# A change to a kernel

A Trainium2 kernel in raw Bass for eight cores. Each change is traced through the code before it is run; then its result is given, and at the end why.

## The inputs

From the reference program:

~~~python
D_MODEL = 1024
BATCH = 1
SEQ = 1024
DEPTH = 1
DEC_BATCH = 1
DEC_SEQ = 512
PAST_LEN = 128
GRID_W = 64
HEAD_DIM = 64
ATTN_HEADS = 8
ATTN_KV_HEADS = 2
ATTN_GROUP = ATTN_HEADS // ATTN_KV_HEADS
ATTN_WIDTH = ATTN_HEADS * HEAD_DIM
KV_WIDTH = ATTN_KV_HEADS * HEAD_DIM
Q_BLOCK = 128
ROPE_THETA = 10000.0
RWKV_HEADS = 8
RWKV_HEAD = 64
RWKV_WIDTH = RWKV_HEADS * RWKV_HEAD
DECAY_LORA = 64
AAA_LORA = 64
GATE_LORA = 128
N_DIR = 2
LNX_EPS = 64e-5
N_BRANCH = 2
D_FF = ((-(-8 * D_MODEL // 3) + 255) // 256) * 256
NORM_EPS = 1e-6
OFF_Q = 0
OFF_K = OFF_Q + ATTN_WIDTH
OFF_V = OFF_K + KV_WIDTH
OFF_R = OFF_V + KV_WIDTH
OFF_RK = OFF_R + RWKV_WIDTH
OFF_RV = OFF_RK + RWKV_WIDTH
OFF_WD = OFF_RV + RWKV_WIDTH
OFF_AD = OFF_WD + N_DIR * DECAY_LORA
OFF_GD = OFF_AD + N_DIR * AAA_LORA
OFF_GATE = OFF_GD + GATE_LORA
IN_COLS = OFF_GATE + N_BRANCH * D_MODEL
SHIFT_COLS = OFF_GATE - OFF_R
kernel_name = "hybrid_axial_gqa_rwkv7_bidir_encoder"
_drawn_inputs = setup_inputs
def setup_inputs(seed: int = 0) -> dict:
    key = jax.random.key(seed)
    ks = jax.random.split(key, 32)
    nrm = lambda k, shape, s: jax.random.normal(k, shape, jnp.float32) * s
    gain = lambda k, shape: 1.0 + 0.05 * jax.random.normal(k, shape, jnp.float32)
    L = DEPTH
    return {
        "x_prompt": nrm(ks[0], (BATCH, SEQ, D_MODEL), 1.0),
        "x_sample": nrm(ks[1], (DEC_BATCH, DEC_SEQ, D_MODEL), 1.0),
        "ln_mix_pre": gain(ks[2], (L, D_MODEL)),
        "ln_mix_post": gain(ks[3], (L, D_MODEL)),
        "ln_ffn_pre": gain(ks[4], (L, D_MODEL)),
        "ln_ffn_post": gain(ks[5], (L, D_MODEL)),
        "w_in": nrm(ks[6], (L, D_MODEL, IN_COLS), D_MODEL ** -0.5),
        "q_gain": gain(ks[7], (L, HEAD_DIM)),
        "k_gain": gain(ks[8], (L, HEAD_DIM)),
        "shift_mu": jax.random.uniform(ks[9], (L, SHIFT_COLS), jnp.float32),
        "w0": jax.random.uniform(ks[10], (L, N_DIR, RWKV_WIDTH), jnp.float32, -6.0, 0.0),
        "w_up": nrm(ks[11], (L, N_DIR, DECAY_LORA, RWKV_WIDTH), 0.5 * DECAY_LORA ** -0.5),
        "a0": nrm(ks[12], (L, N_DIR, RWKV_WIDTH), 0.2),
        "a_up": nrm(ks[13], (L, N_DIR, AAA_LORA, RWKV_WIDTH), 0.2 * AAA_LORA ** -0.5),
        "g_up": nrm(ks[14], (L, GATE_LORA, RWKV_WIDTH), GATE_LORA ** -0.5),
        "k_k": 0.85 + nrm(ks[15], (L, RWKV_WIDTH), 0.05),
        "k_a": gain(ks[16], (L, RWKV_WIDTH)),
        "r_k": nrm(ks[17], (L, RWKV_HEADS, RWKV_HEAD), 0.1),
        "lnx_w": gain(ks[18], (L, RWKV_WIDTH)),
        "lnx_b": nrm(ks[19], (L, RWKV_WIDTH), 0.01),
        "w_branch": nrm(ks[20], (L, N_BRANCH, ATTN_WIDTH, D_MODEL), ATTN_WIDTH ** -0.5),
        "w_out": nrm(ks[21], (L, D_MODEL, D_MODEL), D_MODEL ** -0.5),
        "w_ffn_in": nrm(ks[22], (L, D_MODEL, 2 * D_FF), D_MODEL ** -0.5),
        "w_ffn_out": nrm(ks[23], (L, D_FF, D_MODEL), D_FF ** -0.5),
    }
def setup_inputs(seed=0):
    import zlib
    import numpy as np
    out = dict(_drawn_inputs(seed))
    spreads = {}
    factors = {'q_gain': 8.0, 'k_gain': 8.0, 'w_up': 2.75, 'lnx_b': 26.205, 'k_k': 3.248, 'lnx_w': 3.169}
    for name, (base, spread) in spreads.items():
        noise = np.random.default_rng([zlib.crc32(name.encode()), seed]).standard_normal(out[name].shape)
        drawn = base * np.exp(spread * noise) if base else spread * noise
        out[name] = __import__('jax').numpy.asarray(drawn.astype(out[name].dtype))
    for name, factor in factors.items():
        out[name] = (out[name] * factor).astype(out[name].dtype)
    return out
~~~

## The kernel

This version passes the check below. Parts that the changes do not touch are left out, as marked.

~~~python
from contextlib import ExitStack
import numpy as np
import concourse.bass as bass
from concourse import mybir
F32 = mybir.dt.float32
F32R = mybir.dt.float32r
ALU = mybir.AluOpType
ACT = mybir.ActivationFunctionType
AX = mybir.AxisListType
P = 128
CORES = 8
D = 1024
KD = D // P
N_PROMPT, N_SAMPLE = 1024, 512
TB = 256
# ... lines 16 to 21 left out
SLOTS_PRE = PRE // P
NCH = N // P
HD = 64
# ... lines 25 to 45 left out
class Arena:
    def __init__(self, nc, ctx, tag):
        self.nc, self.ctx, self.tag = nc, ctx, tag
    def sb(self, name, shape, dt=F32):
        return self.ctx.enter_context(self.nc.sbuf_tensor(f"{self.tag}_{name}", list(shape), dt))
    def ps(self, name, shape=(P, 512), dt=F32):
        return self.ctx.enter_context(self.nc.psum_tensor(f"{self.tag}_{name}", list(shape), dt))
def product(pe, out, w, x, kt, start=True, stop=True):
    for k in range(kt):
        for part, (a, b) in enumerate(((0, 0), (1, 0), (0, 1))):
# ... lines 56 to 58 left out
class Steps:
    def __init__(self, sem, rounds):
        self.sem, self.at, self.ends, n = sem, {}, [], 0
        self.order = []
        for r, names in enumerate(rounds):
            for name in names:
                n += 1
                self.at[r, name] = n
                self.order.append((r, name))
            self.ends.append(n)
        self.next = 0
    def value(self, rnd, name):
        return self.at[rnd, name]
    def whole(self, rounds):
        return self.ends[rounds - 1]
    def done(self, ins, rnd, name):
        assert self.order[self.next] == (rnd, name), ((rnd, name), self.order[self.next])
        self.next += 1
        ins.then_inc(self.sem, 1)
# ... lines 78 to 82 left out
    def __init__(self, a, spare):
        self.spare = spare
        self.pre = spare[:, 0:PAIRS * 3 * PRE].rearrange("p (a c n) -> p a c n", a=PAIRS, c=3)
        self.vt = a.sb("vt", [P, PAIRS, NCH, P])
        self.keep = a.sb("keep", [P, PAIRS, SLOTS_PRE - 1])
        self.left, self.right = a.sb("left", [P, PAIRS, NPRE]), a.sb("right", [P, PAIRS])
        self.mid, self.end = (a.sb(m, [P, PAIRS, 2, CB]) for m in ("mido", "endo"))
        self.between = a.sb("between", [P, PAIRS, 2])
    def add_own(self, a):
        self.own = a.sb("x_own", [P, PAIRS, 4, 2, TB])
class Constants:
    def __init__(self, a):
        self.par, self.sel = a.sb("par", [P, NPAR, PAIRS]), a.sb("sel", [P, NSEL])
        self.hs, self.id, self.ones = (a.sb(m, [P, P]) for m in ("hs", "id", "ones"))
        self.ln = [a.sb(name, [P, KD]) for name in self.NORMS]
        self.rkh, self.ka1 = a.sb("rkh", [P, PAIRS]), a.sb("ka1", [P, PAIRS])
        self.rstd_own = a.nc.dram_tensor("rstd_own", [P, TB], F32, kind="Internal").ap()
    def load(self, sp, at, const_in):
# ... lines 101 to 106 left out
class Preparation:
    def __init__(self, engines, sync_start, finished, PR, work):
        self.sync, self.pool, self.act, self.dve, self.pe = engines
        self.sync_start, self.finished, self.PR, self.work = sync_start, finished, PR, work
PIECES = 14
def preparation(a, sem, kind, const, scaled, at, uT, wd_s, ad_s, gd_s, lora_ready, stored, bonus_s=None, gt_s=None, lent=None):
# ... lines 113 to 133 left out
    PR = lent["PR"] if OWN else a.ps("PR", [P, 1024])
# ... lines 135 to 148 left out
    def load(sp, u, tile, block, loaded):
# ... lines 150 to 179 left out
    def act_piece(act, u, piece):
        p = u
        done = lambda ins, name: act_prep.done(ins, u, name)
# ... lines 183 to 185 left out
        one = TB if OWN else PRE
        def sigmoids(tile, base, off):
            for b in range(parts):
                ins = act.activation(tile[:, b * TB:(b + 1) * TB], PR[:, off + b * TB:off + (b + 1) * TB],
# ... lines 190 to 193 left out
                act.wait_ge(dve_prep.sem, dve_prep.value(u - 1, "before"))
# ... lines 195 to 217 left out
        if piece == 8:
            dve_did("before")
            if OWN:
                for name, tile, srcs in (("er", er_s, ((cum_s, -C), (sig_s, C))),
# ... lines 222 to 225 left out
                    for d, (src, scale) in enumerate(srcs):
                        t = slice(d * TB, (d + 1) * TB)
                        ins = act.activation(tile[:, t], src[:, t], ACT.Exp, scale=scale)
# ... lines 229 to 253 left out
    def dve_piece(dve, u, piece):
        p = u
        done = lambda ins, name: dve_prep.done(ins, u, name)
        mine = lambda name: dve.wait_ge(dve_prep.sem, dve_prep.value(u, name))
# ... lines 258 to 261 left out
        one = TB if OWN else PRE
# ... lines 263 to 280 left out
        if piece == 2:
            act_did("sig")
            for c in range(w // P):
                t = slice(c * P, (c + 1) * P)
                ins = dve.tensor_tensor_scan(cum_s[:, t], ones_s[:, :], sig_s[:, t], 0.0, ALU.mult, ALU.add)
# ... lines 286 to 314 left out
            done(dve.tensor_tensor(sig_s[:, 0:w], cum_s[:, 0:w], sig_s[:, 0:w], ALU.subtract), "before")
# ... lines 316 to 345 left out
        done = lambda ins, name: pe_prep.done(ins, u, name)
# ... lines 347 to 353 left out
        one = TB if OWN else PRE
# ... lines 355 to 393 left out
class Rope:
    def __init__(self, a, sem, const, scaled, at, uT, k_att, bank):
        self.const, self.at, self.uT, self.bank = const, at, uT, bank
        room = scaled.spare[:, 2 * 3 * PRE:4 * 3 * PRE]
        pair3 = 3 * PRE
        self.q_s, self.o, self.cos, self.sin = (room[:, i:i + N] for i in (0, N, pair3, pair3 + N))
        self.swap = room[:, pair3 + 2 * N:pair3 + 2 * N + P]
        self.x, self.kept = (k_att, self.q_s), (B_K, B_Q[0])
        self.rms, self.gains, self.eps = a.sb("rms", [P, CB * NB * 2]), a.sb("gains", [P, GROUPS]), a.sb("eps", [P, 1])
        (self.consts_in, self.eps_set, self.tables_in, self.squares, self.sums, self.roots, self.inverted, self.spread, self.turned,
         self.normed, self.with_cos, self.with_sin, self.swapped, self.added, self.stored) = (sem(m) for m in (
             "consts_in", "eps_set", "tables_in", "squares", "sums", "roots", "inverted", "spread", "turned", "normed", "with_cos",
             "with_sin", "swapped", "added", "stored"))
# ... lines 407 to 483 left out
def project(nc, const, uT, scaled, wd_s, ad_s, k_att, br_s, gt_s, at):
    ctx = ExitStack()
    with ctx:
        a = Arena(nc, ctx, "pr")
        sem = lambda name: ctx.enter_context(nc.semaphore("pr_" + name))
# ... lines 489 to 550 left out
        def walk(begin, end, piece, step):
            for n, (b, g) in enumerate(PRODUCTS):
                begin(b, g)
                if n:
                    end(*PRODUCTS[n - 1])
                for what in ROPE.get(n, ()):
                    step(*what)
                u, beside = divmod(n - START, BESIDE)
                for i in range(PIECES):
                    if 0 <= u < PAIRS and AFTER[i] == beside:
                        piece(u, i)
            end(*PRODUCTS[-1])
        def nothing(*_):
            pass
        with nc.Block() as block:
            @block.sync
            def _(sp):
                def load(b):
# ... lines 569 to 571 left out
                def begin(b, g):
# ... lines 573 to 601 left out
            def _(pool):
                def end(b, g):
                    if g == NB - 1:
# ... lines 605 to 608 left out
                        pool.tensor_tensor(t_s[:, first(b):NB, :], u[:, :, 0:TB], u[:, :, 2:HALO], ALU.add).then_inc(neighbours, 1)
# ... lines 610 to 618 left out
            def _(act):
# ... lines 620 to 624 left out
                def begin(b, g):
# ... lines 626 to 656 left out
            def _(dve):
# ... lines 658 to 663 left out
                def begin(b, g):
                    if g == first(b) and b + 1 < NB_IN:
                        split(b + 1)
                def end(b, g):
# ... lines 668 to 676 left out
                    if g == NB - 1:
# ... lines 678 to 680 left out
                        dve.scalar_tensor_tensor(out=z, in0=t_s[:, first(b):NB, :], scalar=muh[:, b:b + 1], in1=z,
                                                 op0=ALU.mult, op1=ALU.add).then_inc(mixed, 1)
# ... lines 683 to 700 left out
                dve.tensor_scalar(const.ka1[:, :], const.par[:, K_A, :], -1.0, 1.0, ALU.mult, ALU.add).then_inc(par_ready, 1)
# ... lines 702 to 711 left out
            def _(pe):
# ... lines 713 to 721 left out
                def begin(b, g):
# ... lines 723 to 735 left out
def attend_and_prepare(nc, const, first_tiles, banks, begin, scaled, br_s, gt_s, wd_s, ad_s, k_att, uT, at):
    ctx = ExitStack()
    with ctx:
        a = Arena(nc, ctx, "at")
        sem = lambda name: ctx.enter_context(nc.semaphore("at_" + name))
# ... lines 741 to 754 left out
        after = 3 * TB + P
# ... lines 756 to 764 left out
        own = preparation(Arena(nc, ctx, "po"), lambda name: ctx.enter_context(nc.semaphore("po_" + name)), "own",
# ... lines 766 to 790 left out
        def walk(prep, attend, start):
            work = [(u, piece) for u in range(PAIRS) for piece in range(PIECES)]
            done = 0
            for i, step in enumerate(ATTEND):
                attend(*step)
                while done < len(work) and done < (i - NORMED) * len(work) / (PREPARED - NORMED):
                    prep(*work[done])
                    done += 1
                for s in BEGIN.get(step, ()):
                    start(*s)
        def start(eng, function):
            def run(what, r, n):
                if (what, r, n) == Begin.FRONTS[0][0]:
                    own.finished(eng)
                function(eng, what, r, n)
            return run
        with nc.Block() as block:
            @block.sync
            def _(sp):
# ... lines 810 to 819 left out
                        sp.dma_start(gd_s[:, :], uT[B_GD][:, PRE:N]).then_inc(lora_in, 16)
                sp.dma_start(vals_s[:, :], uT[B_V]).then_inc(vals_in, 16)
                begin.load(sp)
                walk(lambda u, i: own.sync(sp, u, i), lambda *_: None, start(sp, begin.sync))
            @block.gpsimd
# ... lines 825 to 831 stand in the diff
                    if what == "parts":
                        if u:
                            act.wait_ge(shifted, u * NI)
                        act.wait_ge(heads_in[u], 48)
                        for tile, hi in ((kx[u], k_hi), (qx[u], q_hi)):
# ... lines 837 to 848 left out
                walk(lambda u, i: own.act(act, u, i), attend, lambda *_: None)
            @block.vector
            def _(dve):
                def attend(what, u, *i):
                    if what == "parts" and u == 0:
                        dve.wait_ge(rows_in, 32)
                        for tile, rows, scale in ((q_hi, qu_s, 1.0), (k_hi, ku_s, 1.0), (q_lo, qu_s, 0.0), (k_lo, ku_s, 0.0)):
                            ins = dve.tensor_scalar(tile[HD:P, :], rows[HD:P, :], scale, None, ALU.mult)
                        ins.then_inc(rows_set, 1)
                    if what == "values":
                        for t in (2 * u, 2 * u + 1):
                            dve.wait_ge(v_turned, t + 1)
                            for h in U2:
                                ins = dve.tensor_copy(va[h][:, t, 0:HD], bank(third, t % 2)[:, h * HD:(h + 1) * HD])
                            ins.then_inc(va_ready, 1)
# ... lines 864 to 881 left out
                    if what == "normal":
# ... lines 883 to 889 left out
                        for j in range(TG // TB):
                            h = u * GH + g * (TG // TB) + j
                            cols = slice(j * TB, (j + 1) * TB)
                            ins = dve.tensor_tensor(br_s[h % 2 * HD:h % 2 * HD + HD, h // 2, :], bank(third, g)[0:HD, cols],
                                                    rec[:, cols], ALU.mult)
                        ins.then_inc(norm_step, 1)
# ... lines 896 to 948 left out
BLOCK = 16
NBLK = P // BLOCK
SOLVED = 2 * 4 * NBLK
# ... lines 952 to 955 left out
class First:
    def __init__(self, a):
        self.causal = a.sb("causal", [P, 2, 2, P])
        self.same, self.eye = a.sb("same", [P, HD]), a.sb("eye", [SOLVED, BLOCK * BLOCK])
        self.slots = a.sb("abk", [P, FIRST_SLOTS * 16 * P])
        part = lambda i, n: self.slots[:, i * 8 * P:(i + n) * 8 * P]
        self.qu, self.ku, self.vals, self.small, self.sq_up, self.work = (
            part(0, 1), part(1, 1), part(2, 1), part(3, 1), part(4, 1), part(5, 3))
        self.UL = a.sb("UL", [2 * SOLVED, BLOCK, BLOCK])
        self.Zb, self.prod = (a.sb(m, [SOLVED, BLOCK, BLOCK]) for m in ("Zb", "prod"))
        self.Zc = [a.sb(f"Zc{i}", [P, 4, BLOCK]) for i in range(2)]
# ... lines 967 to 969 left out
        return dict(tiles, work=self.work, PR=banks)
class Begin:
    FRONTS = [[("front", 0, n) for n in range(FRONT - 1)], [("front", 1, n) for n in range(FRONT - 1)],
              [("front", 2, n) for n in range(FRONT - 1)], [("front", 3, n) for n in range(FRONT - 1)]]
# ... lines 974 to 981 stand in the diff
    PP = PAIRS // 2
    ROUNDS = [("pre", pp, s) for pp in range(PP) for s in range(SLOTS_PRE)]
    ROUNDS += [("own", p, i) for p in range(PAIRS) for i in range(CB)]
    NR = len(ROUNDS)
    NM = NR // 2
    own = lambda r: ROUNDS[r][0] == "own"
# ... lines 988 to 1000 left out
    causal_s, same_s, eye_s = first.causal, first.same, first.eye
    SL, SZ = AHEAD + 3, 4
# ... lines 1003 to 1006 left out
    U_s, L_s = first.UL[0:SOLVED, :, :], first.UL[SOLVED:2 * SOLVED, :, :]
    Zb_s, prod_s, Zc_s = first.Zb, first.prod, first.Zc
    Zt_s = prod_s
# ... lines 1010 to 1013 left out
    def x(r, d, name, q=slice(0, P)):
        i = chunk(r, d)[0]
        cols = slice(i * P, (i + 1) * P)
        if own(r):
            return scaled.own[q, pair_of(r, d), "arbk".index(name), d, cols]
        return scaled.pre[q, pair_of(r, d), "abk".index(name), cols]
    TABLES = 16 * 4
    tables_in, masks_in, zeroed, entered, fetched = (
        sem(m) for m in ("tables_in", "masks_in", "zeroed", "entered", "fetched"))
    rounds = lambda pre, own_: [own_ if own(r) else pre for r in range(NR)]
    same = lambda names: [names] * NR
    quad = lambda d, h: slice((2 * d + h) * HD, (2 * d + h + 1) * HD)
    def corner(r, d, h):
        return quad(0 if own(r) else d, h)
    pe_front = Steps(sem("pe_front"), rounds(["head0", "head1"], ["head0_0", "head1_0", "head0_1", "head1_1"]))
    dve_front = Steps(sem("dve_front"), rounds(["head0", "head1"], ["head0_0", "head1_0", "head0_1", "head1_1"]))
# ... lines 1030 to 1036 stand in the diff
    a_out, blocks_in, z_out, z_in = (sem(n) for n in ("a_out", "blocks_in", "z_out", "z_in"))
    z_outs = lambda m: 16 * sum(2 if own_pair(i) else 1 for i in range(m))
    END = LEVELS - 1
    z_zeroed = sem("z_zeroed")
    first_own = lambda r: own(r) and not own(r - SZ)
    zeroed_for = lambda r: SZ + r - PP * SLOTS_PRE + 1
    pairs = lambda names: [names] * NM
    pe_level = Steps(sem("pe_level"), pairs([
        *(f"{m}{n}_{i}" for n in range(END) for m in ("T", "X", "Z") for i in R2),
        *(f"{m}{END}_{i}" for m in ("T", "Z") for i in R2)]))
    corners = lambda m: D2 if own_pair(m) else (0,)
    dve_level = Steps(sem("dve_level"), [[
        *(f"{m}{n}_{i}" for n in range(END) for m in ("T", "X") for i in R2),
        *(f"T{END}_{i}" for i in R2), *(f"Z{END}_{i}{d}" for i in R2 for d in corners(m))] for m in range(NM)])
    act_level = Steps(sem("act_level"), pairs([
        *(f"Z{n}_{i}" for n in range(END - 1) for i in R2), *(f"Z{END - 1}_{i}{h}" for i in R2 for h in range(2))]))
    pe_scan = Steps(sem("pe_scan"), same([f"{m}_{d}" for m in ("p", "u", "ys") for d in D2]))
# ... lines 1054 to 1056 left out
    dve_scan = Steps(sem("dve_scan"), [
        [f"{'y' if own(r) else 'take'}_{d}" for d in D2 if own(r) or taken(r)] for r in range(NR)])
    act_scan = Steps(sem("act_scan"), [
# ... lines 1060 to 1065 left out
    def walk(front, solve, turn, level, scan):
        for _, r, n in Begin.LATER:
            front(r, n)
        for r in range(2):
            for what in ("bk", "X"):
                turn(r, what)
        for m in range(NM):
            for i, (n, part) in enumerate(PARTS):
                level(m, n, part)
                if m:
                    for rr, step in SCANS[i]:
                        scan(2 * m - 2 + rr, step)
                if m + 1 < NM and i < len(STEPS):
                    solve(m + 1, i)
                for rr, step in FRONTS[i]:
                    if 2 * m + AHEAD + rr < NR:
                        front(2 * m + AHEAD + rr, step)
            for r in (2 * m + 2, 2 * m + 3):
                for what in ("bk", "X"):
                    if r < NR:
                        turn(r, what)
        for rr in range(2):
            for step in range(SCAN):
                scan(NR - 2 + rr, step)
    def nothing(*_):
        pass
    def place(m, d, rr, h):
        at = ((2 * d + rr) * 2 + h) * NBLK
        return slice(at, at + NBLK)
    def send_front(sp, r, n):
        if n == FRONT - 1:
            m, rr = r // 2, r % 2
            sp.wait_ge(dve_front.sem, dve_front.value(r, last_of(r, 1)))
# ... lines 1099 to 1105 stand in the diff
            for d in D2:
                tile = L_s if own(r) and d else U_s
                for h in range(2):
                    sp.dma_start(tile[place(m, d, rr, h), :, :], by_block[:, :, 2 * d + h, 0:BLOCK])\
# ... lines 1110 to 1116 stand in the diff
                    sp.dma_start(blocks_z[m, d].rearrange("r h b n -> (r h b) n"),
                                 tile[q, :, :].rearrange("p j i -> p (j i)")).then_inc(z_out, 16)
            else:
                sp.dma_start(blocks_z[m].rearrange("d r h b n -> (d r h b) n"),
                             Zb_s[:, :, :].rearrange("p j i -> p (j i)")).then_inc(z_out, 16)
            if m:
                sp.wait_ge(pool_turn.sem, pool_turn.whole(2 * m))
            sp.wait_ge(z_out, z_outs(m + 1))
            for rr in range(2):
                for d in D2:
                    src = blocks_z[m, d, rr].rearrange("h b (j i) -> (b j) h i", i=BLOCK)
                    sp.dma_start(Zc_s[rr][:, 2 * d:2 * d + 2, :], src).then_inc(z_in, 16)
    def mask_front(dve, r, n):
        tile = abk_s[r % SL]
        if n == 0 and r == 0:
            dve.wait_ge(masks_in, 16 * 4)
        if n == 0 and r >= SL:
            dve.wait_ge(pe_scan.sem, pe_scan.whole(r - SL + 1))
            dve.wait_ge(a_out, 16 * (r - SL + 1))
        if own(r) and n in (1, 3):
            d = n // 2
            mask = causal_s[:, d, :, :].unsqueeze(1).broadcast_to([P, 2, 2, P])
            for h in range(2):
                name = f"head{h}_{d}"
                dve.wait_ge(pe_front.sem, pe_front.value(r, name))
                dve_front.done(dve.tensor_tensor(
                    tile[:, :, d, :].rearrange("p m (a h n) -> p m a h n", a=2, h=2)[:, :, :, h, :],
                    FR[h][:, :].rearrange("p (m a n) -> p m a n", m=2, a=2), mask, ALU.mult), r, name)
        if not own(r) and n == 1:
            mask = causal_s[:, 0, 0:1, :].unsqueeze(1).broadcast_to([P, 2, 2, P])
            for h in range(2):
                name = f"head{h}"
                dve.wait_ge(pe_front.sem, pe_front.value(r, name))
# ... lines 1150 to 1167 stand in the diff
            if j > 1:
# ... lines 1169 to 1181 stand in the diff
                pe.wait_ge(act_turn.sem, act_turn.value(r - AHEAD + 1, ("X", "bk")[h]))
            elif r:
                pe.wait_ge(dve_front.sem, dve_front.value(r - 1, last_of(r - 1, h)))
        def products(of, moving, suffix):
            last = len(of) - 1
            for i, (d, name) in enumerate(of):
                for h in range(2):
                    q = half(h)
                    cols = moving(d, q)
                    w = FR[h].shape[1] // len(of)
                    mm = pe.matmul(FR[h][:, i * w:(i + 1) * w], x(r, d, name, q), cols, start=True, stop=True)
                    if i == last:
                        pe_front.done(mm, r, f"head{h}{suffix}")
        if own(r) and n in (1, 3):
# ... lines 1196 to 1206 left out
            products([(d, m) for m in "bk" for d in D2], lambda d, q: x(r, d, "a", q), "")
    def load_masks(sp):
        for tile, src in ((causal_s[:], at["causal"].rearrange("d a p n -> p d a n")), (eye_s[:], at["eye"]),
                          *((same_s[half(h), :], at["same_block"][half(h), half(h)]) for h in range(2))):
# ... lines 1211 to 1217 stand in the diff
            a = Arena(nc, stage, "rw")
            level_s = a.sb("level", [P, 2, END, HD])
            abk_s.extend(a.sb(f"abk{s}", [P, 2, 2, 4 * P]) for s in range(FIRST_SLOTS, SL))
            bk_s = [a.sb(f"bk{s}", [P, 2, 2, P]) for s in range(SZ)]
            Z = [a.sb(f"Z{s}", [P, 2, 2, P]) for s in range(SZ)]
# ... lines 1223 to 1227 left out
            SN = [a.ps(f"SN{i}") for i in D2]
# ... lines 1229 to 1231 left out
            S = lambda r, d: S_own[:, pair_of(r, d), d, :] if own(r) else S_pre[:, d, :]
            with nc.Block() as block:
                @block.sync
                def _(sp):
# ... lines 1236 to 1239 left out
                    def scan(r, n):
                        if r == FETCH_AT and n == 0:
                            sp.wait_ge(pe_scan.sem, pe_scan.whole(PP * SLOTS_PRE))
                            fetch_end(sp, fetched)
                            sp.dma_start(spare_parts(scaled.spare)[3][1], const.rstd_own).then_inc(fetched, 16)
                    walk(lambda r, n: send_front(sp, r, n), lambda m, part: send_solution(sp, m, part), nothing, nothing, scan)
                    sp.wait_ge(fetched, 16 * (2 + FETCHED))
                @block.gpsimd
                def _(pool):
                    def turn(r, what):
                        if what == "X":
                            pool.wait_ge(z_in, 4 * 16 * (r // 2 + 1))
                            if r >= SZ:
                                pool.wait_ge(pe_level.sem, pe_level.whole((r - SZ) // 2 + 1))
                            pool_turn.done(pool.tensor_tensor(
                                ZB[r % SZ][:, :].rearrange("p (c b i) -> p c b i", c=4, i=BLOCK),
                                Zc_s[r % 2][:, :, :].unsqueeze(2).broadcast_to([P, 4, HD // BLOCK, BLOCK]),
                                same_s[:, :].rearrange("p (b i) -> p b i", i=BLOCK).unsqueeze(1)
                                .broadcast_to([P, 4, HD // BLOCK, BLOCK]), ALU.mult), r, "Z")
# ... lines 1259 to 1267 stand in the diff
                        if what == "bk":
                            if r >= SZ:
                                act.wait_ge(pe_scan.sem, pe_scan.value(r - SZ, "ys_1"))
                            act.wait_ge(pe_turn.sem, pe_turn.value(r, "bk"))
                            act_turn.done(act.activation(bk_s[r % SZ][:, :, :, :].rearrange("p a b n -> p (a b n)"),
                                                         FR[1][:, :], ACT.Copy), r, "bk")
                        if what == "X":
                            if r >= SZ:
                                act.wait_ge(dve_level.sem, dve_level.whole((r - SZ) // 2 + 1))
                            act.wait_ge(pe_turn.sem, pe_turn.value(r, "X"))
                            act_turn.done(act.activation(X[r % SZ][:, :], FR[0][:, 0:4 * HD], ACT.Copy), r, "X")
                    def level(m, n, part):
                        if part == "Z":
                            for i in R2:
                                r = 2 * m + i
                                act.wait_ge(pe_level.sem, pe_level.value(m, f"Z{n}_{i}"))
                                if n < END - 1:
                                    act_level.done(act.activation(ZB[r % SZ][:, :], Z_ps[i], ACT.Copy), m, f"Z{n}_{i}")
                                else:
                                    if m == 0 and i == 0:
                                        act.wait_ge(z_zeroed, SZ)
# ... lines 1289 to 1294 left out
                    def scan(r, n):
                        for d in D2:
# ... lines 1297 to 1302 left out
                            if n == 4 and goes_on(r):
                                p, s = pair_of(r, d), step_of(r)
                                act.wait_ge(pe_scan.sem, pe_scan.value(r, f"ys_{d}"))
                                for h in range(2):
                                    q = half(h)
                                    scale = scaled.between[q, p, d:d + 1] if own(r) else scaled.keep[q, p, s:s + 1]
                                    ins = act.activation(S(r, d)[q, q], SN[d][q, q], ACT.Copy, scale=scale)
# ... lines 1310 to 1312 left out
                def _(dve):
                    def front(r, n):
                        mask_front(dve, r, n)
                        if ("front", r, n) == Begin.LATER[0]:
                            for tile in (S_pre, S_own, y_s):
                                ins = dve.memset(tile[:], 0.0)
                            ins.then_inc(zeroed, 1)
                            dve.wait_ge(zeroed, 1)
                    def level(m, n, part):
                        for i in R2:
                            r = 2 * m + i
                            first, second = quarters(r, 0)
                            if part in ("T", "X"):
                                dve.wait_ge(pe_level.sem, pe_level.value(m, f"{part}{n}_{i}"))
# ... lines 1327 to 1336 left out
                            if part == "T" and n == END:
                                q, cols = (slice(0, P), slice(0, 2 * HD)) if own(r) else (second, slice(0, 4 * HD))
                                dve_level.done(dve.tensor_copy(T[i][q, cols], T_ps[i][q, cols]), m, f"T{n}_{i}")
                            if part == "end":
                                dve.wait_ge(pe_level.sem, pe_level.value(m, f"Z{n}_{i}"))
# ... lines 1342 to 1349 left out
                    def scan(r, n):
                        if n == 0 and own(r) and step_of(r) == 0:
                            p = pair_of(r, 0)
                            dve.wait_ge(dve_scan.sem, dve_scan.whole(PP * SLOTS_PRE))
# ... lines 1354 to 1356 left out
                        for d in D2:
                            if n == 5 and own(r):
# ... lines 1359 to 1362 left out
                                dve_scan.done(dve.tensor_tensor(y, SN[d][:, 3 * P:4 * P], y, ALU.add), r, f"y_{d}")
                            if n == 5 and taken(r):
# ... lines 1365 to 1368 left out
                                for h in range(2):
                                    q = half(h)
                                    ins = dve.scalar_tensor_tensor(
                                        out=S_own[q, p, 0, q], in0=SN[d][q, q], scalar=scaled.left[q, p, k:k + 1],
                                        in1=S_own[q, p, 0, q], op0=ALU.mult, op1=ALU.add)
# ... lines 1374 to 1380 stand in the diff
                        last = min(r + AHEAD - 1, NR - 1)
                        if r % 2:
                            pe.wait_ge(act_turn.sem, act_turn.value(r - 1, what))
                        elif what == "bk":
                            pe.wait_ge(dve_front.sem, dve_front.value(last, last_of(last, 1)))
# ... lines 1386 to 1391 left out
                        if what == "X":
                            pe.wait_ge(pool_turn.sem, pool_turn.value(r, "Z"))
# ... lines 1394 to 1398 left out
                    def level(m, n, part):
# ... lines 1400 to 1402 left out
                        for i in R2:
                            r = 2 * m + i
                            xs, zb, z, t = X[r % SZ], ZB[r % SZ], Z[r % SZ], T[i]
                            if part == "T":
                                if n == 0:
                                    pe.wait_ge(act_turn.sem, act_turn.value(r, "X"))
                                    if m:
                                        pe.wait_ge(dve_level.sem, dve_level.whole(m))
# ... lines 1411 to 1423 left out
                            if part == "X":
                                if n:
                                    pe.wait_ge(act_level.sem, act_level.value(m, f"Z{n - 1}_{i}"))
# ... lines 1427 to 1436 left out
                            if part == "end":
                                dve_did(f"T{n}_{i}")
                                for h in range(2):
                                    pe.wait_ge(act_level.sem, act_level.value(m, f"Z{n - 1}_{i}{h}"))
# ... lines 1441 to 1446 left out
                    def scan(r, n):
                        done = lambda ins, name: pe_scan.done(ins, r, name)
                        act_did = lambda name: pe.wait_ge(act_scan.sem, act_scan.value(r, name))
                        for d in D2:
# ... lines 1451 to 1453 left out
                            if n == 0:
                                if r == 0:
                                    pe.wait_ge(zeroed, 1)
                                if r:
                                    pe.wait_ge(dve_scan.sem, dve_scan.whole(r))
                                    pe.wait_ge(act_scan.sem, act_scan.whole(r))
# ... lines 1460 to 1467 left out
                            if n == 1:
                                if d == 0:
                                    pe.wait_ge(dve_level.sem, dve_level.whole(r // 2 + 1))
                                act_did(f"p_{d}")
                                if d and first_own(r):
                                    pe.wait_ge(z_zeroed, zeroed_for(r))
# ... lines 1474 to 1504 left out
    at = 2 * KD * TB
# ... lines 1506 to 1513 left out
def finish(nc, yT, br_s, y_s, gt_s, spare, weights, const):
    ctx = ExitStack()
    with ctx:
        a = Arena(nc, ctx, "fi")
        sem = lambda name: ctx.enter_context(nc.semaphore("fi_" + name))
# ... lines 1519 to 1551 left out
        TURN = a.ps("turn")[:, 0:T]
# ... lines 1553 to 1560 left out
        stat, y_squares, y_stds, turned, mixed, br_ready = (
            sem(n) for n in ("stat", "y_squares", "y_stds", "turned", "mixed", "br_ready"))
# ... lines 1563 to 1578 left out
        with nc.Block() as block:
# ... lines 1580 to 1593 left out
            def _(pool):
                for n in range(2):
                    for k in range(POOL_ADDS if n else KD):
                        pool.wait_ge(scaled, KD * n + k + 1)
                        pool.tensor_tensor(x_s[:, k, :], x_s[:, k, :], m_s[:, k, :], ALU.add).then_inc(added, 1)
# ... lines 1599 to 1656 left out
            def _(dve):
# ... lines 1658 to 1661 left out
                def centre_y():
                    dve.tensor_reduce(mean[:, :], y, AX.X, ALU.add).then_inc(stat, 1)
# ... lines 1664 to 1676 left out
                def branch(b):
                    dve.wait_ge(turned, b + 1)
                    o = br_s[:, KW + b, :]
                    dve.scalar_tensor_tensor(out=o, in0=TURN, scalar=par_s[:, LN_W, b:b + 1],
                                             in1=o, op0=ALU.mult, op1=ALU.add).then_inc(mixed, 1)
                    dve.wait_ge(mixed, b + 1)
                    ins = dve.scalar_tensor_tensor(out=o, in0=o, scalar=par_s[:, LN_B, b:b + 1],
                                                   in1=gt_s[:, b, :], op0=ALU.add, op1=ALU.mult)
                    if b == KW - 1:
                        ins.then_inc(br_ready, 1)
# ... lines 1687 to 1701 left out
                def gather(n, k):
                    dve.wait_ge(squares, n * (KD + 1) + k + 1)
                    if k:
                        if k > 1:
                            dve.wait_ge(gathered, n * KD + k - 1)
                        dve.tensor_tensor(sq_s[:, 0, :], sq_s[:, 0, :], sq_s[:, k, :], ALU.add).then_inc(gathered, 1)
                def gather_x2():
                    dve.wait_ge(squares, KD + 1)
                    for i, half in enumerate((KD // 2, KD // 4, KD // 8)):
                        if i:
                            dve.wait_ge(halved, i)
                        ins = dve.tensor_tensor(sq_s[:, 0:half, :], sq_s[:, 0:half, :], sq_s[:, half:2 * half, :], ALU.add)
                        ins.then_inc(halved if half > 1 else gathered, 1)
# ... lines 1715 to 1730 left out
                for j in range(JOBS):
# ... lines 1732 to 1747 left out
                    if kind == "branch":
# ... lines 1749 to 1752 left out
                        for b, tile in enumerate((p_s, q_s)):
                            ins = dve.tensor_tensor(tile[k % 2][:, :], ga_s[:, b, k, :], branch_ps(k, b), ALU.mult)
# ... lines 1755 to 1799 left out
            def _(pe):
# ... lines 1801 to 1805 left out
                for j in range(JOBS):
                    kind, k, i, kt = kind_of(j)
                    whi, wlo = w_hi[j % RING], w_lo[j % RING]
                    def part(out, w0, n, xs, x0=0, **flags):
# ... lines 1810 to 1876 left out
class Share:
    def __init__(self, core):
        self.prompt = core < NB
        self.n = N_PROMPT if self.prompt else N_SAMPLE
        n_blocks = self.n // TB
        self.block = core if self.prompt else (core - NB) % n_blocks
        before = [(b, False) for b in range(self.block)]
        after = [(b, True) for b in range(n_blocks - 1, self.block, -1)]
        empty = [None] * (NPRE - len(before) - len(after))
        self.prefix = empty + before + after
        self.turn = len(empty) + len(before) - 1 if before else None
        self.has_after = bool(after)
# ... lines 1889 to 1973 left out
    for core in range(CORES):
# ... lines 1975 to 1979 left out
        own = dict(core_constants(share))
# ... lines 1981 to 1987 left out
def build(nc, shapes):
    at = {n: nc.dram_tensor(n, shape, F32, kind="ExternalInput").ap() for n, shape in shapes.items()}
    yT = nc.dram_tensor("yT", (P, KD, TB), F32, kind="ExternalOutput").ap()
    uT = nc.dram_tensor("uT", [NB_IN, P, N], F32, kind="Internal").ap()
    rounds = PAIRS // 2 * SLOTS_PRE + PAIRS * CB
    blocks_a = nc.dram_tensor("blocks_a", [rounds, NBLK * (BLOCK * 4 * P + BLOCK)], F32, kind="Internal").ap()
    blocks_z = nc.dram_tensor("blocks_z", [rounds // 2, 2, 2, 2, NBLK, BLOCK * BLOCK], F32, kind="Internal").ap()
    with nc.sbuf_tensor("branches", [P, 2 * KW, TB], F32) as br_s, nc.sbuf_tensor("rw_gate", [P, KW, TB], F32) as gt_s, \
            nc.sbuf_tensor("y", [P, CB, WIDTH], F32) as y_s, nc.sbuf_tensor("spare", [P, PAIRS * 3 * PRE], F32) as spare, \
            ExitStack() as always:
        const = Constants(Arena(nc, always, "co"))
        with ExitStack() as ctx:
            scaled = Scaled(Arena(nc, ctx, "sc"), spare)
            with nc.sbuf_tensor("states", [P, PAIRS, 2, P], F32) as states, nc.sbuf_tensor("ring", [P, 2, 4 * P], F32) as ring:
# ... lines 2002 to 2005 left out
                with ExitStack() as own:
                    scaled.add_own(Arena(nc, own, "so"))
                    first = First(Arena(nc, own, "rf"))
                    banks = own.enter_context(nc.psum_tensor("rw_FR", [P, 8 * P], F32))
                    begin, go_on = recurrence(nc, own, const, y_s, states, ring, scaled, first, banks, blocks_a, blocks_z,
# ... lines 2011 to 2023 left out
~~~

## The check

Each version is built for the chip and then run in the instruction-level simulator with its race detector on. The run must end, and the outputs must be finite and agree with the reference within bounds. A version can fail by a data race, a semaphore race, a deadlock, NaN or inf, wrong values, a read of memory that it has not written, or a refusal by the build. The simulator fills memory that was never written with NaN and refuses most reads of bytes that still belong to an earlier tile. The race detector takes semaphore waits and drains, with what follows from them, as order. Queue order serves between TensorE's matmuls and transposes, except in the row-tile case below; on another engine it does not order a compute instruction's write after an earlier compute instruction's read, whatever the distance. It also counts as data races, when nothing orders them, two engines on one PSUM bank and 32-partition quadrant, reads included; two matmuls from different row tiles of one tiling mode into one bank and quadrant; and two Pool instructions in which different Q7 cores both read or both write the same 16 partitions, the cores being counted from each operand's start partition. A wait on an engine's compute instruction covers its earlier compute instructions. Most reads of SBUF or PSUM bytes last written under another tensor's name are refused, padding included.

## Change 1, to the kernel above

~~~diff
--- before.py
+++ after.py
@@ -825,7 +825,7 @@
             def _(pool):
                 for u in U2:
                     pool.dma_start(va[u][:, :, HD:P], at["valid"].rearrange("p (t n) -> p t n", t=NT)).then_inc(va_set, 16)
-                walk(lambda u, i: own.pool(pool, u, i), lambda *_: None, lambda *_: None)
+                walk(lambda u, i: own.pool(pool, u, i), lambda *_: None, start(pool, begin.pool))
             @block.scalar
             def _(act):
                 def attend(what, u, *i):
@@ -974,8 +974,8 @@
     LATER = [("front", 2, FRONT - 1), ("front", 3, FRONT - 1)]
     SENDS = [[("front", r, FRONT - 1)] for r in range(2)]
     SOLVE = [("solve", 0, part) for part in range(3)]
-    def __init__(self, load, sync, dve, pe):
-        self.load, self.sync, self.dve, self.pe = load, sync, dve, pe
+    def __init__(self, load, sync, pool, dve, pe):
+        self.load, self.sync, self.pool, self.dve, self.pe = load, sync, pool, dve, pe
 def recurrence(nc, ctx, const, y_s, S_own, ring, scaled, first, banks, blocks_a, blocks_z, fetch_end, at):
     sem = lambda name: ctx.enter_context(nc.semaphore("rw_" + name))
     D2 = R2 = range(2)
@@ -1030,7 +1030,7 @@
     STEPS = (range(1, 6), range(6, 11), range(11, BLOCK - 1))
     columns_ = [x for j in range(1, BLOCK - 1) for x in (f"prod{j}", f"Z{j}")]
     own_pair = lambda m: own(2 * m)
-    dve_solve = Steps(sem("dve_solve"), [
+    pool_solve = Steps(sem("pool_solve"), [
         ["upper", "start", *columns_, "turned"] if own_pair(m) else ["start", *columns_] for m in range(NM)])
     pool_turn, pe_turn, act_turn = (Steps(sem(f"{e}_turn"), same(n)) for e, n in (
         ("pool", ["Z"]), ("pe", ["bk", "X"]), ("act", ["bk", "X"])))
@@ -1099,7 +1099,7 @@
             sp.dma_start(blocks_a[r, 0:P * 4 * P].rearrange("(j d x) -> j d x", d=2, x=2 * P),
                          abk_s[r % SL][:, 0, :, 0:2 * P]).then_inc(a_out, 16)
             if m:
-                sp.wait_ge(dve_solve.sem, dve_solve.whole(m))
+                sp.wait_ge(pool_solve.sem, pool_solve.whole(m))
             sp.wait_ge(a_out, 16 * (r + 1))
             by_block = blocks_a[r].rearrange("(b x) -> b x", b=NBLK)[:, 0:BLOCK * 4 * P]\
                 .rearrange("b (j h i) -> b j h i", h=4, i=P)
@@ -1110,7 +1110,7 @@
                         .then_inc(blocks_in, 16)
     def send_solution(sp, m, part):
         if part == len(STEPS) - 1:
-            sp.wait_ge(dve_solve.sem, dve_solve.whole(m + 1))
+            sp.wait_ge(pool_solve.sem, pool_solve.whole(m + 1))
             if own_pair(m):
                 for d, tile in enumerate((Zb_s, Zt_s)):
                     q = slice(d * SOLVED // 2, (d + 1) * SOLVED // 2)
@@ -1150,18 +1150,22 @@
                 dve_front.done(dve.tensor_tensor(
                     tile[:, :, :, head(h)], FR[h][:, :].rearrange("p (m d n) -> p m d n", m=2, d=2), mask,
                     ALU.mult), r, name)
-    def solve_blocks(dve, m, part):
-        done = lambda ins, name: dve_solve.done(ins, m, name)
-        mine = lambda name: dve.wait_ge(dve_solve.sem, dve_solve.value(m, name))
+    def solve_blocks(pool, m, part):
+        done = lambda ins, name: pool_solve.done(ins, m, name)
+        mine = lambda name: pool.wait_ge(pool_solve.sem, pool_solve.value(m, name))
         U, right = U_s, slice(SOLVED // 2, SOLVED)
         if part == 0:
-            dve.wait_ge(blocks_in, 2 * 4 * 16 * (m + 1))
+            if m == 0:
+                pool.wait_ge(masks_in, 16 * 4)
+            else:
+                pool.wait_ge(pool_turn.sem, pool_turn.whole(2 * m))
+            pool.wait_ge(blocks_in, 2 * 4 * 16 * (m + 1))
             if own_pair(m):
-                done(dve.tensor_copy(U[right, :, :], L_s[right, :, :].rearrange("p j i -> p i j")), "upper")
+                done(pool.tensor_copy(U[right, :, :], L_s[right, :, :].rearrange("p j i -> p i j")), "upper")
                 mine("upper")
             if m:
-                dve.wait_ge(z_out, z_outs(m))
-            done(dve.tensor_tensor(Zb_s[:, :, :], U[:, :, :], eye_s[:, :].rearrange("p (j i) -> p j i", i=BLOCK),
+                pool.wait_ge(z_out, z_outs(m))
+            done(pool.tensor_tensor(Zb_s[:, :, :], U[:, :, :], eye_s[:, :].rearrange("p (j i) -> p j i", i=BLOCK),
                                    ALU.add), "start")
             mine("start")
         for j in STEPS[part]:
@@ -1169,13 +1173,13 @@
                 mine(f"Z{j - 1}")
             cols = slice(j + 1, BLOCK)
             shape = [SOLVED, j, BLOCK - j - 1]
-            done(dve.tensor_tensor(prod_s[:, 0:j, cols], Zb_s[:, 0:j, j:j + 1].broadcast_to(shape),
+            done(pool.tensor_tensor(prod_s[:, 0:j, cols], Zb_s[:, 0:j, j:j + 1].broadcast_to(shape),
                                    U[:, j:j + 1, cols].broadcast_to(shape), ALU.mult), f"prod{j}")
             mine(f"prod{j}")
-            done(dve.tensor_tensor(Zb_s[:, 0:j, cols], Zb_s[:, 0:j, cols], prod_s[:, 0:j, cols], ALU.add), f"Z{j}")
+            done(pool.tensor_tensor(Zb_s[:, 0:j, cols], Zb_s[:, 0:j, cols], prod_s[:, 0:j, cols], ALU.add), f"Z{j}")
         if part == len(STEPS) - 1 and own_pair(m):
             mine(f"Z{BLOCK - 2}")
-            done(dve.tensor_copy(Zt_s[right, :, :], Zb_s[right, :, :].rearrange("p j i -> p i j")), "turned")
+            done(pool.tensor_copy(Zt_s[right, :, :], Zb_s[right, :, :].rearrange("p j i -> p i j")), "turned")
     def front_products(pe, r, n):
         def bank_free(h):
             if r >= AHEAD and r % 2 == 0:
@@ -1211,7 +1215,8 @@
             sp.dma_start(tile, src).then_inc(masks_in, 16)
     begin = Begin(load_masks,
                   lambda sp, what, r, n: (send_front if what == "front" else send_solution)(sp, r, n),
-                  lambda dve, what, r, n: (mask_front if what == "front" else solve_blocks)(dve, r, n),
+                  lambda pool, what, r, n: solve_blocks(pool, r, n) if what == "solve" else None,
+                  lambda dve, what, r, n: mask_front(dve, r, n) if what == "front" else None,
                   lambda pe, what, r, n: front_products(pe, r, n) if what == "front" else None)
     def run():
         with ExitStack() as stage:
@@ -1259,9 +1264,10 @@
                             if first_own(r):
                                 pool.wait_ge(pe_scan.sem, pe_scan.value(r - SZ, "u_1"))
                                 pool.memset(Z[r % SZ][half(0), 1, :, half(1)], 0.0).then_inc(z_zeroed, 1)
+                                pool.wait_ge(z_zeroed, zeroed_for(r))
                     for tile in Z:
                         pool.memset(tile[:], 0.0).then_inc(z_zeroed, 1)
-                    walk(nothing, nothing, turn, nothing, nothing)
+                    walk(nothing, lambda m, part: solve_blocks(pool, m, part), turn, nothing, nothing)
                 @block.scalar
                 def _(act):
                     def turn(r, what):
@@ -1374,7 +1380,7 @@
                                     if not goes_on(r):
                                         ins = dve.tensor_scalar(S_own[q, p, 1, q], SN[d][q, q], scaled.right[q, p:p + 1], None, ALU.mult)
                                 dve_scan.done(ins, r, f"take_{d}")
-                    walk(front, lambda m, part: solve_blocks(dve, m, part), nothing, level, scan)
+                    walk(front, nothing, nothing, level, scan)
                 @block.tensor
                 def _(pe):
                     def turn(r, what):
~~~

### Trace

1. The hunks in order.
- Pool's `walk` in the attention block gets `start(pool, begin.pool)`.
- `Begin.__init__` gains `pool`, placed third.
- `dve_solve` becomes `pool_solve`, same step names.
- Two SP waits (before the block loads, before the solution sends) use the new name.
- `solve_blocks` issues on Pool: buffers `U_s`, `L_s`, `Zb_s`, `prod_s`/`Zt_s`, `eye_s`. It gains waits on `masks_in` (m = 0) and `pool_turn` (m > 0).
- `Begin(...)` splits the solve from the DVE function.
- Pool waits on `z_zeroed` after its quarter memset.
- Pool's main `walk` takes the solve; DVE's loses it.

2. Do the constructor arguments match? The call passes load, sync, pool, dve, pe, and the signature is `load, sync, pool, dve, pe`. The DVE lambda does nothing for "solve" and the Pool lambda nothing for "front". They match.

3. Are the new operands legal on Pool? All are SBUF and fp32; the Trainium skill's GPSIMD page bars PSUM, and none is used. `NBLK` is 8, so `SOLVED` = 2·4·8 = 64. `U_s` is partitions 0–63 of `UL`, `L_s` is 64–127. `Zb_s`, `prod_s` and `eye_s` start at 0. "upper" reads `L_s[32:64]`, partitions 96–127, and writes `U[32:64]`, partitions 32–63: 32 on each side. Step-0 broadcasts already occur in Pool's `ZB` product. Nothing here is refused.

4. What did DVE supply by program order that Pool lacks? DVE waited `masks_in` 64 in `mask_front` at r = 0, and "start" reads `eye_s`. Pool now has `pool.wait_ge(masks_in, 16 * 4)`. `load_masks` issues causal, eye and two `same_s` halves: 4·16 = 64. Later rounds stay covered, since the semaphore only grew.

5. Is Pool past the preparation before it touches these tiles? `start` calls `own.finished(eng)` at `FRONTS[0][0]`, and `run` calls it before the function, so Pool reaches it even though its "front" is empty. The body of `finished` is left out; SP already makes this call. The solve's first operands are also behind `blocks_in`, whose DMAs follow masked fronts.

6. Block counts: each round sends 2 d × 2 h = 4 DMAs of 16, so a pair adds 128. Waits: m = 0 → 128, m = 1 → 256, matching `2 * 4 * 16 * (m + 1)`. Could pair m+1's increments fill pair m's wait? SP holds that pair's loads with `pool_solve.whole(m + 1)`, which includes the solve that made the wait. No mixing.

7. The chain inside a pre pair, m = 0: "start" writes `Zb_s`, `mine("start")`; prod1 reads row 1 of `U` and column 1 of `Zb_s`, `mine("prod1")`; Z1 writes `Zb_s`; j = 2 begins with `mine("Z1")`. A middle trip, j = 6, opens part 1 with `mine("Z5")`. The last, j = 14, has shape [64, 14, 1]. Every read after write and write after read has a completed-semaphore wait.

8. The next pair's overwrites. "start" for m = 1 rewrites `Zb_s`, read by z_out DMAs; `pool.wait_ge(z_out, z_outs(m))` stands before it. prod1 overwrites `prod_s`, read by the last Z14: SP waited `pool_solve.whole(1)` before the loads whose `blocks_in` Pool awaits. For own pairs `prod_s` is also `Zt_s`, read by the second z_out DMA; `z_outs` counts two DMAs there. Ordered.

9. Core mismatch: "upper" uses cores 0 and 1 on partitions 96–127 (reads) and 32–63 (writes), while natural instructions use cores 6–7 and 2–3 there. What Pool work precedes it?
- The `ZB` turns of rounds up to 2m−1: `pool_turn.whole(2 * m)`, awaited before "upper". For pair m+1 solved in iteration m, rounds through 2m+1 are turned before that iteration, so the value is reachable.
- The quarter memset on `half(0)`, issued after its turn, so `pool_turn` does not cover it. The added `z_zeroed` wait does: `zeroed_for(r)` is 4 plus the own-round index plus 1, so 5, 6, 7, 8 after the four initial memsets.
- The previous solve, "turned" included: through `pool_solve.whole` and `blocks_in`.
After "upper" comes `mine("upper")` before the natural-core "start".

10. "turned" likewise uses cores 0 and 1 on 32–63. Before it stands `mine(f"Z{BLOCK - 2}")`. After it the next Pool instruction is the turn of the same pair, which waits `z_in` 64·(r//2+1). SP issues those DMAs only after `pool_solve.whole(m + 1)` and `z_out`. So "turned" has completed. For the last pair the same turn follows.

11. Can Pool's two jobs lock each other? In iteration m Pool runs solve(m+1) in parts 0–2, then turns 2m+2 and 2m+3. solve(m+1) needs blocks loaded by the previous iteration's fronts, or `LATER` for pair 1; the exact `FRONTS` table is left out. The SP loads for a later pair need that solve, which is ahead in Pool's order. Turn 2m+2 needs z_in of pair m+1, sent after the solve just ended, plus `pe_level` of pair m−1. A first-own turn also needs `pe_scan` "u_1" of round 2m−2, which PE scans inside iteration m before asking for that turn. PE awaits `pool_turn` for 2m+2 only afterwards. No arrow points back to a later Pool instruction.

12. The start-up: SP's `send_solution(0, 2)` awaits `pool_solve.whole(1)`; Pool's part 0 needs only masks and blocks issued earlier on SP. `finished` cannot wait on Pool work still to come, if all preparation pieces precede `BEGIN`; those tables are left out, but the other engines use the same walk order.

13. Which waits did DVE lose? `blocks_in`, `z_out`, and its own solve values. Does a remaining DVE write lean on them? `mask_front` reuse has its own `pe_scan` and `a_out` waits. DVE's "end" write into `Z[r % SZ]` after scan r−4's read: it waits `pe_level` for Z of pair m, and PE scanned r−4 in iteration m−1, earlier in PE order, so that wait covers it. T copies wait `pe_level` too. Readers of the solve's result get it through SP, whose two waits were renamed.

14. Uninitialised bytes: for an own pair d = 1 blocks go to `L_s[32:64]`, d = 0 to `U_s[0:32]`, and "upper" fills all of `U[32:64]`. "start" fills all of `Zb_s`, and Z_j reads exactly the `prod_s` region prod_j wrote. "turned" fills the half sent. Nothing unwritten is read.

15. Weighing: no fault was met. The riskiest new access is "upper" after the quarter memset, writing partitions 32–63 from other cores; `pool.wait_ge(z_zeroed, zeroed_for(r))` closes it, with `pool_turn.whole(2 * m)` for the turns. The remaining doubt sits in left-out lines, `finished` and the step tables. The forecast is a pass.

Verdict before the run: it passes the check (chance of passing: 86 in 100).

### Result

The version passed the check. It also gave the right result on a Trainium2 chip.

## Why change 1 passed

A near version failed with a data race:

~~~text
RaceCondition: Serialization hazard (Pool instruction with Q7 core 2 writing SBUF partitions 32-47 then Pool instruction with Q7 core 0 writing SBUF partitions 32-47): the earlier instruction is Pool instruction #287 and engine Pool is only synchronized with Pool instructions through #286 when the current instruction issues; two Q7 cores both reading, or both writing, the same 16 SBUF partitions at the same time can corrupt data and hang the Pool engine (seen on trn2 hardware). Make the Pool engine wait for the earlier instruction's completion before it issues the current one.
Earlier instruction:
[cut]
~~~

From that version to this one:

~~~diff
--- before.py
+++ after.py
@@ -1265,4 +1265,5 @@
                                 pool.wait_ge(pe_scan.sem, pe_scan.value(r - SZ, "u_1"))
                                 pool.memset(Z[r % SZ][half(0), 1, :, half(1)], 0.0).then_inc(z_zeroed, 1)
+                                pool.wait_ge(z_zeroed, zeroed_for(r))
                     for tile in Z:
                         pool.memset(tile[:], 0.0).then_inc(z_zeroed, 1)
~~~

The riskiest place is "upper". It writes `U[right]`, partitions 32–63, with start partition 32, so core 0 writes 32–47. The printed part of the message does not name the earlier instruction, but the one line that removes the fault waits for the count of the quarter memset `pool.memset(Z[r % SZ][half(0), 1, :, half(1)], 0.0)`, so that memset is it: it starts at partition 0, so core 2 writes 32–47.

The rule comes from the message. Two Q7 cores must not both read, or both write, the same 16 partitions at the same time, so Pool has to wait for the earlier instruction's completion first. The Trainium skill's GPSIMD page agrees that consecutive Pool instructions are no barrier between cores.

`pool.wait_ge(pool_turn.sem, pool_turn.whole(2 * m))` covers Pool work only through the last turn. The memset is issued after that turn's `tensor_tensor`, which fits "only synchronized with Pool instructions through #286" against #287. The near version differs only in lacking `pool.wait_ge(z_zeroed, zeroed_for(r))`.

With that line Pool waits for the count that the memset itself raises: 5, 6, 7, 8 after the four initial memsets. "turned", the other write from start 32, is protected by `mine(f"Z{BLOCK - 2}")`.

The trace in hindsight. The forecast was right. Step 9 decided it: it set the memset against "upper", saw that `pool_turn` does not cover a memset issued after its turn, and closed the case with the added wait.

Recounted values agree: 64 on `masks_in`, 128 per pair on `blocks_in`, 64 per pair on `z_in`, `zeroed_for` from 5.

Step 9 does not list the four initial memsets of `Z`; the turns issued after them, awaited through `pool_turn`, cover them.

Steps 5, 11 and 12 rested on left-out lines: the body of `finished`, the `FRONTS` table and the `BEGIN` tables. The pass settles these doubts for the simulator, and the run on the chip gave the right result too.

To carry over. When work moves to Pool, compare start partitions of its operands with those of Pool instructions issued before it. Where different Q7 cores both read, or both write, the same 16 partitions, check for a completion wait that covers the very last such instruction, not just the one before it.
